# A change to a kernel

A Trainium2 kernel in Tile. Each change is traced through the code before it is run; then its result is given, and at the end why.

## The inputs

From the reference program:

~~~python
D_MODEL = 2048
BATCH = 1
SEQ = 256
DEPTH = 2
CHUNK = 64
PE_DIM = 256
EPS = 1e-6
RNN_WIDTH = 2048
RNN_BLOCKS = 16
RNN_BLOCK = 128
CONV_WIDTH = 4
LRU_C = 8.0
ATT_HEADS = 16
HEAD_DIM = 128
KV_HEADS = 4
ATT_WIDTH = 2048
KV_WIDTH = 512
IDX_HEADS = 16
IDX_DIM = 64
TOPK_MAX = 256
Q_BLOCK = 128
N_BUCKETS = 32
MAX_DISTANCE = 128
SG_CHUNK = 128
SG_GROUPS = 16
SG_GROUP = 128
SG_WIDTH = 2048
EVEN_SPLITS = (RNN_WIDTH, RNN_WIDTH, ATT_WIDTH, KV_WIDTH, KV_WIDTH, ATT_WIDTH, IDX_HEADS * IDX_DIM, IDX_DIM, IDX_HEADS)
EVEN_IN = 2 * RNN_WIDTH + 2 * ATT_WIDTH + 2 * KV_WIDTH + IDX_HEADS * IDX_DIM + IDX_DIM + IDX_HEADS
ODD_IN = 3 * SG_WIDTH
N_EVEN = (DEPTH + 1) // 2
N_ODD = DEPTH // 2
kernel_name = 'hybrid_rglru_dsa_sgu_trunk'
_first_inputs = setup_inputs
~~~

The reference program's inputs, by name, type and shape:

~~~text
x: float32 [1, 256, 2048]
p: float32 [2, 1, 256, 256]
norm_gain: float32 [2, 2048]
rel_bias: float32 [32, 16]
even_w_in: float32 [1, 2048, 10320]
conv_w: float32 [1, 4, 2048]
conv_b: float32 [1, 2048]
lru_w_r: float32 [1, 16, 128, 128]
lru_b_r: float32 [1, 16, 128]
lru_w_i: float32 [1, 16, 128, 128]
lru_b_i: float32 [1, 16, 128]
lru_lambda: float32 [1, 2048]
q_norm: float32 [1, 128]
k_norm: float32 [1, 128]
even_w_out: float32 [1, 4096, 2048]
odd_w_in: float32 [1, 2048, 6144]
sg_ln_g: float32 [1, 2048]
sg_ln_b: float32 [1, 2048]
sg_w_s: float32 [1, 16, 128, 128]
sg_b_s: float32 [1, 16, 128]
odd_w_out: float32 [1, 2048, 2048]
pe_w: float32 [2, 256, 2048]
pe_gate_norm: float32 [2, 2048]
pe_w_gate: float32 [2, 2048, 2048]
~~~

## The kernel

This version passes the check below. Parts that the changes do not touch are left out, as marked.

~~~python
from collections import deque
from contextlib import ExitStack
import concourse.bass as bass
import concourse.tile as tile
from concourse import mybir
from concourse._compat import with_exitstack
import concourse._compat as _compat
def _quiet(msg, *args, **kwargs):
    pass
_compat.warn_once_per_call_stack = _quiet
_compat.log.warn_once_per_call_stack = _quiet
bass.log.warn_once_per_call_stack = _quiet
F32 = mybir.dt.float32
F32R = mybir.dt.float32r
AF = mybir.ActivationFunctionType
OP = mybir.AluOpType
AX = mybir.AxisListType
PSUM = bass.MemoryType.PSUM
DRAM = bass.MemoryType.DRAM
T = 256
D = 2048
KT = 16
PAIRS = 8
H = 16
KV = 4
IH = 16
EPS = 1e-6
IDX_SCALE = (64 ** -0.5) * (16 ** -0.5)
NEG = -1e30
OUT_OF_RANGE = -3.0e38
TAKEN = -3.4e38
TAKEN_ABOVE = -3.39e38
GELU_C = 0.7978845608028654
GELU_A = 0.044715
C_NG = 0
C_PG = 32
C_CW = 64
C_CB = 128
C_BR = 144
C_BI = 160
C_LAM = 176
C_QN = 192
C_KN = 193
C_ALL = 194
N_BUCKET_COLS = 384
class Trunk:
    def __init__(self, ctx, tc, a):
        self.tc, self.nc, self.a = tc, tc.nc, a
        pool = lambda name, bufs, **k: ctx.enter_context(tc.tile_pool(name=name, bufs=bufs, **k))
        self.const = pool("const", 1)
        self.small = pool("small", 4)
        self.wraw = pool("wraw", 5)
        self.whl = pool("whl", 4)
        self.buf = pool("buf", 60)
        self.psg = pool("psg", 4, space=PSUM)
        self.psa = pool("psa", 4, space=PSUM)
        self.dram = pool("dram", 1, space=DRAM)
        self.loads, self.chunks = [], []
        self.bg = []
        self.n = 0
        self.done = set()
    def name(self, s):
        self.n += 1
        return f"{s}{self.n}"
    def t(self, shape=(128, 512), dt=F32, name="t"):
        return self.buf.tile(list(shape), dt, tag="b", name=self.name(name))
    def sm(self, shape, name="s"):
        return self.small.tile(shape, F32, tag="s" + "x".join(map(str, shape)), name=self.name(name))
    def kept(self, shape, name="c"):
        return self.const.tile(list(shape), F32, name=self.name(name))
    def pa(self, name="pa"):
        return self.psa.tile([128, 512], F32, tag="a", name=self.name(name))
    def pg(self, name="pg"):
        return self.psg.tile([128, 512], F32, tag="g", name=self.name(name))
    def spawn(self, gen, delay=0):
        self.bg.append([delay, gen])
    def advance(self):
        for e in list(self.bg):
            if e[0] > 0:
                e[0] -= 1
                continue
            try:
                step = next(e[1])
                e[0] = (step or 1) - 1
            except StopIteration:
                self.bg.remove(e)
    def until(self, *keys):
        while not all(k in self.done for k in keys):
            yield
    def load(self, ap, cols):
        self.loads.append((ap, cols))
        return len(self.loads) - 1
    def wl(self):
        i = self.wnext
        self.wnext += 1
        return self.load(self.a["w"][i], 2048)
    def issue_load(self, i):
        ap, cols = self.loads[i]
        raw = self.wraw.tile([128, 2048], F32, tag="raw", name=self.name("raw"))
        self.nc.sync.dma_start(raw[:, :cols], ap)
        self.raw[i] = raw
    def issue_split(self, j):
        nc = self.nc
        load, off, cols, _ = self.chunks[j]
        raw = self.raw[load][:, off:off + cols]
        hi = self.whl.tile([128, 1024], F32R, tag="hi", name=self.name("hi"))
        lo = self.whl.tile([128, 1024], F32R, tag="lo", name=self.name("lo"))
        nc.scalar.activation(hi[:, :cols], raw, AF.Copy)
        lo_ins = nc.vector.tensor_tensor(lo[:, :cols], raw, hi[:, :cols].bitcast(F32), op=OP.subtract)
        self.last_lo = lo_ins
        self.hl[j] = (hi, lo)
    def feed(self, j, ahead=2):
        while self.next_split < len(self.chunks) and self.next_split <= j + ahead:
            need = self.chunks[self.next_split][0]
            while self.next_load < len(self.loads) and self.next_load <= need + 1:
                self.issue_load(self.next_load)
                self.next_load += 1
            self.issue_split(self.next_split)
            self.next_split += 1
    def unit(self, loads, acts, post, n=512, per_load=2, nk=KT, bank=None):
        st = {}
        bank = bank or self.pg
        def mm(c):
            def f(hi, lo):
                if c == 0:
                    st["ps"] = [bank(), bank()]
                xs = acts()
                for t in range(2):
                    ts = slice(t * 128, (t + 1) * 128)
                    ps = st["ps"][t][:, :n]
                    for k in range(2):
                        kt = c * 2 + k
                        xh, xl = xs[kt // 2]
                        wh, wl = hi[:, k * n:(k + 1) * n], lo[:, k * n:(k + 1) * n]
                        xh, xl = xh[:, kt % 2, ts], xl[:, kt % 2, ts]
                        self.nc.tensor.matmul(ps, xh, wh, start=(kt == 0), stop=False)
                        self.nc.tensor.matmul(ps, xh, wl, start=False, stop=False)
                        self.last_mm = self.nc.tensor.matmul(ps, xl, wh, start=False, stop=(kt == nk - 1))
                if c == nk // 2 - 1:
                    post(st["ps"])
            return f
        for c in range(nk // 2):
            self.chunks.append((loads[c // per_load], (c % per_load) * 2 * n, 2 * n, mm(c)))
    def wunit(self, acts, post):
        self.unit([self.wl() for _ in range(4)], acts, post)
    def split(self, src, gain=None, scale=None):
        nc = self.nc
        hi = self.t(src.shape, F32R, "xh")
        lo = self.t(src.shape, F32R, "xl")
        if gain is not None:
            for s in range(2):
                g = gain[:, s:s + 1]
                nc.scalar.activation(hi[:, s], src[:, s], AF.Copy, scale=g)
                nc.vector.scalar_tensor_tensor(lo[:, s], src[:, s], g, hi[:, s].bitcast(F32),
                                               op0=OP.mult, op1=OP.subtract)
        elif scale is not None:
            nc.scalar.activation(hi, src, AF.Copy, scale=scale)
            nc.vector.scalar_tensor_tensor(lo, src, scale, hi.bitcast(F32), op0=OP.mult, op1=OP.subtract)
        else:
            nc.scalar.activation(hi, src, AF.Copy)
            nc.vector.tensor_tensor(lo, src, hi.bitcast(F32), op=OP.subtract)
        return hi, lo
    def fm(self, a0, a1, name="fm"):
        pt = self.pa(name)
        with self.tc.issue_after(self.last_mm.ins):
            for k in range(2):
                for t, x in ((0, a0), (1, a1)):
                    self.nc.tensor.transpose(pt[:, k * T + t * 128:k * T + (t + 1) * 128],
                                             x[:, k * 128:(k + 1) * 128], self.ident)
        return pt.rearrange("p (a b) -> p a b", a=2)
    def rms(self, ss, key):
        nc = self.nc
        m = self.sm([128, 2])
        nc.vector.tensor_reduce(m, ss, axis=AX.X, op=OP.add)
        nc.vector.tensor_scalar(m, m, 1.0 / D, EPS, op0=OP.mult, op1=OP.add)
        r = self.kept([128, 4], "r" + key)
        nc.gpsimd.tensor_tensor(r[:, 0:2], m, self.mhalf[:, 0:2], op=OP.pow)
        nc.gpsimd.tensor_scalar(r[:, 2:4], r[:, 0:2], 0.5, None, op0=OP.mult)
        self.r[key] = r
        self.done.add("r" + key)
    def rt(self, key, t):
        return self.r[key][:, t:t + 1]
    def rth(self, key, t):
        return self.r[key][:, 2 + t:3 + t]
    def consts(self):
        nc, a = self.nc, self.a
        self.cols = self.kept([128, C_ALL], "cols")
        nc.sync.dma_start(self.cols, a["cols"])
        self.ident = self.kept([128, 128], "ident")
        nc.gpsimd.dma_start(self.ident, a["ident"])
        self.mhalf = self.kept([128, 8], "mhalf")
        nc.gpsimd.memset(self.mhalf, -0.5)
        warm = self.kept([128, 8], "warm")
        nc.scalar.activation(warm, self.mhalf, AF.Tanh)
        self.r = {}
    def bias_table(self):
# ... lines 197 to 202 left out
        ps = self.pa("bt")
# ... lines 204 to 207 left out
        bd = self.bias_d = self.dram.tile([H, 128, 512], F32, name="bias_d")
# ... lines 209 to 212 left out
    def lru_params(self):
        nc = self.nc
        lam = self.cols[:, C_LAM:C_LAM + 16]
        sm = lambda: self.kept([128, 16], "lp")
        ab, e, w, w2, acc, den = sm(), sm(), sm(), sm(), sm(), sm()
        self.sp2, self.spm4 = sm(), sm()
        self.hbr, self.hbi = sm(), sm()
        nc.vector.scalar_tensor_tensor(ab, lam, -1.0, lam, op0=OP.mult, op1=OP.max)
        nc.vector.tensor_scalar(self.hbr, self.cols[:, C_BR:C_BR + 16], 0.5, None, op0=OP.mult)
        nc.vector.tensor_scalar(self.hbi, self.cols[:, C_BI:C_BI + 16], 0.5, None, op0=OP.mult)
        nc.scalar.activation(e, ab, AF.Exp, scale=-1.0)
        nc.vector.tensor_scalar(den, e, 2.0, None, op0=OP.add)
        nc.vector.reciprocal(den, den)
        nc.vector.tensor_tensor(w, e, den, op=OP.mult)
        nc.vector.tensor_tensor(w2, w, w, op=OP.mult)
        nc.vector.tensor_scalar(acc, w2, 1.0 / 17, 1.0 / 15, op0=OP.mult, op1=OP.add)
        for k in (13, 11, 9):
            nc.vector.tensor_tensor(acc, acc, w2, op=OP.mult)
            nc.vector.tensor_scalar(acc, acc, 1.0 / k, None, op0=OP.add)
        for k in (7, 5, 3, 1):
            nc.vector.tensor_tensor(acc, acc, w2, op=OP.mult)
            nc.vector.tensor_scalar(acc, acc, 1.0 / k, None, op0=OP.add)
        nc.vector.tensor_tensor(acc, acc, w, op=OP.mult)
        nc.vector.tensor_scalar(ab, lam, -1.0, 0.0, op0=OP.mult, op1=OP.max)
        nc.vector.scalar_tensor_tensor(acc, acc, 2.0, ab, op0=OP.mult, op1=OP.add)
        nc.vector.tensor_scalar(self.sp2, acc, 2.0, None, op0=OP.mult)
        nc.vector.tensor_scalar(self.spm4, acc, -4.0, None, op0=OP.mult)
    def idx_task(self, i, ps):
        nc = self.nc
        cp = lambda o, x: nc.scalar.activation(o, x, AF.Copy)
# ... lines 243 to 275 left out
    def iq_task(self, j):
# ... lines 277 to 279 left out
        pt = self.fm(self.iq[j // 2][0][:, o:o + T], self.iq[j // 2][1][:, o:o + T], "iqt")
# ... lines 281 to 284 left out
        for step in range(3):
# ... lines 286 to 295 left out
            if step < 2:
# ... lines 297 to 301 left out
                for i in range(2):
                    r = self.t([128, 384], name="rl")
                    nc.scalar.activation(r, ps[i][:, :384], AF.Relu)
                    rl.append((2 * step + i, r))
            if step == 1 and j < 3:
                self.spawn(self.iq_task(j + 1))
            yield 2
        if j == 3:
# ... lines 310 to 321 left out
        self.mb = self.kept([128, 384], "mb")
        nc.vector.tensor_scalar(self.mb, sc, TAKEN_ABOVE, NEG, op0=OP.is_gt, op1=OP.mult)
        self.done.add("mask")
    def evac(self, ps, key, name):
        out = []
        for t in range(2):
            x = self.t(name=name)
            self.nc.scalar.activation(x, ps[t], AF.Copy, scale=self.rt(key, t))
            out.append(x)
        return out
    def head_sums(self, xs, ss):
        sq = self.t([128, 128], name="sq")
        for t in range(2):
            for h in range(4):
                x = xs[t][:, h * 128:(h + 1) * 128]
                self.nc.vector.scalar_tensor_tensor(sq, x, 1.0, x, op0=OP.mult, op1=OP.mult, accum_out=ss[:, t, h:h + 1])
    def flat(self, x):
        return x.rearrange("p a b -> p (a b)")
    def k_task(self, ps):
        nc = self.nc
        yield from self.until("rx")
        ks = self.evac(ps, "x", "k")
        yield
        ss = self.sm([128, 2, 4])
        self.head_sums(ks, ss)
        yield
        rk = self.sm([128, 2, 4])
        nc.vector.tensor_scalar(rk, ss, 1.0 / 128, EPS, op0=OP.mult, op1=OP.add)
        nc.gpsimd.tensor_tensor(self.flat(rk), self.flat(rk), self.mhalf, op=OP.pow)
        yield
        for t in range(2):
# ... lines 353 to 364 left out
        self.done.add("k")
    def v_task(self, ps):
        self.v = self.evac(ps, "x", "v")
        self.done.add("v")
        yield
    def q_task(self, g, ps):
        nc = self.nc
        qs = self.evac(ps, "x", "q")
        yield
        ss = self.sm([128, 2, 4])
# ... lines 375 to 390 left out
    def head_pair(self, g, p, qT):
# ... lines 392 to 410 left out
        parts = ((0, 256, 1), (256, 384, 0))
# ... lines 412 to 458 left out
        yield
    def gb_task(self, g, ps):
        nc = self.nc
        out = []
        for t in range(2):
            th = self.t(name="gb")
            nc.scalar.activation(th, ps[t], AF.Tanh, scale=self.rth("x", t))
            nc.vector.scalar_tensor_tensor(th, th, 1.0, ps[t], op0=OP.add, op1=OP.mult)
            out.append(th)
        self.sgb[g] = out
        self.done.add(f"gb{g}")
        yield
    def ga_task(self, c, ps):
        nc = self.nc
        xs = self.evac(ps, "x", "ga")
# ... lines 474 to 480 left out
        for p in range(2):
# ... lines 482 to 484 left out
            yield 2
    def xa_task(self, c, ps):
        nc = self.nc
        xs = self.evac(ps, "x", "xa")
        yield 2
        st = [None, None]
# ... lines 491 to 500 left out
        for p, (a0, d, ti) in enumerate(st):
# ... lines 502 to 508 left out
            self.ya[j] = self.split(h)
    def lru_gates(self, j, xa, st, p):
        nc = self.nc
        col = lambda c: self.cols[:, c:c + 1]
# ... lines 513 to 523 left out
        wh, wl = self.split(w)
# ... lines 525 to 528 left out
        for gate, b in ((0, self.hbr), (1, self.hbi)):
# ... lines 530 to 536 left out
            for s in range(2):
                f = 2 * j + s
                nc.scalar.activation(x[:, s], pg[:, s * T:(s + 1) * T], AF.Tanh, bias=b[:, f:f + 1], scale=0.5)
            th.append(x)
        yield
        tr, ti = th
        d = self.t([128, 2, T], name="tt")
        a0 = self.t([128, 2, T], name="a0")
        for s in range(2):
            f = 2 * j + s
            nc.scalar.activation(d[:, s], tr[:, s], AF.Tanh, bias=self.sp2[:, f:f + 1], scale=self.sp2[:, f:f + 1])
            nc.scalar.activation(a0[:, s], tr[:, s], AF.Exp, bias=self.spm4[:, f:f + 1], scale=self.spm4[:, f:f + 1])
        nc.vector.scalar_tensor_tensor(ti, ti, 1.0, xc, op0=OP.add, op1=OP.mult)
        yield
        nc.vector.scalar_tensor_tensor(d, a0, 1.0, d, op0=OP.add, op1=OP.mult)
        nc.vector.tensor_scalar(a0, d, -1.0, 1.0, op0=OP.mult, op1=OP.add)
        nc.vector.scalar_tensor_tensor(d, d, 2.0, d, op0=OP.subtract, op1=OP.mult)
        nc.vector.tensor_scalar(d, d, 0.0, -0.25, op0=OP.min, op1=OP.mult)
        st[p] = (a0, d, ti)
    def squares(self, h, key, c, t):
        if c == 0 and t == 0:
            self.ss[key] = self.kept([128, 2, 4], "ss")
        j = self.t(name="junk")
        self.nc.scalar.activation(j, h, AF.Square, accum_out=self.ss[key][:, t, c:c + 1])
    def to_acts(self, hs, c, key, gain_col):
        for p in range(2):
            j = 2 * c + p
            o = p * T
            g = self.cols[:, gain_col + 2 * j:gain_col + 2 * j + 2]
            self.hs.setdefault(key, {})[j] = self.split(self.fm(hs[0][:, o:o + T], hs[1][:, o:o + T], "ht"), g)
        for t in range(2):
            self.squares(hs[t], key, c, t)
        if c == 3:
            self.rms(self.ss[key], key)
    def load_x(self, c, name="xr"):
        xs = []
        for t in range(2):
            x = self.t(name=name)
            self.nc.sync.dma_start(x, self.a["x"][t * 128:(t + 1) * 128, c * 512:(c + 1) * 512])
            xs.append(x)
        return xs
    def add_x_task(self, c, ps):
        xs = self.load_x(c)
        yield
        for t in range(2):
            self.nc.vector.tensor_tensor(xs[t], ps[t], xs[t], op=OP.add)
        self.h[c] = xs
    def add_h_task(self, c, layer, ps):
        hs = self.h[c]
        for t in range(2):
            self.nc.vector.tensor_tensor(hs[t], ps[t], hs[t], op=OP.add)
        self.to_acts(hs, c, f"g{layer}", C_PG + 16 * layer)
        yield
    def gate_task(self, c, layer, ps):
        nc = self.nc
        yield from self.until(f"rg{layer}")
        key = f"g{layer}"
        e = self.e.pop((layer, c))
        hs = self.h[c]
        last = layer == 1 and c == 3
        step = 256 if last else 512
        for t in range(2):
            z = self.t(name="z")
            for o in range(0, 512, step):
                s = slice(o, o + step)
                nc.scalar.activation(z[:, s], ps[t][:, s], AF.Tanh, scale=self.rth(key, t))
                nc.vector.scalar_tensor_tensor(z[:, s], z[:, s], 1.0, e[t][:, s], op0=OP.add, op1=OP.mult)
                nc.vector.scalar_tensor_tensor(hs[t][:, s], z[:, s], 0.5, hs[t][:, s], op0=OP.mult, op1=OP.add)
                if layer == 1:
                    nc.sync.dma_start(self.a["out"][t * 128:(t + 1) * 128, c * 512 + o:c * 512 + o + step], hs[t][:, s])
        if layer == 0:
            self.to_acts(hs, c, "o", C_NG + 16)
        yield
    def load_p(self, layer):
        p = self.t([128, 2, T], name="p")
        self.nc.gpsimd.dma_start(p, self.a["pT"][layer])
        yield 2
        self.pT[layer] = {0: self.split(p)}
    def gelu2(self, xs):
        nc = self.nc
        ys = []
        for x in xs:
            y = self.t(name="ge")
            nc.scalar.activation(y, x, AF.Square)
            nc.vector.scalar_tensor_tensor(y, y, 1.0 / GELU_A, x, op0=OP.add, op1=OP.mult)
            ys.append(y)
            yield
        for x, y in zip(xs, ys):
            nc.scalar.activation(y, y, AF.Tanh, scale=GELU_C * GELU_A)
            nc.vector.scalar_tensor_tensor(x, y, 1.0, x, op0=OP.add, op1=OP.mult)
            yield
    def ov_task(self, c, ps):
        nc = self.nc
        yield from self.until("ro")
        if c == 0:
            self.st = [self.kept([128, 4, 6], "bn") for t in range(2)]
        vs = self.evac(ps, "o", "v")
        yield from self.gelu2(vs)
        for t in range(2):
            nc.vector.bn_stats(self.st[t][:, c], vs[t])
            self.ov[c, t] = vs[t]
        yield
        if c == 3:
            yield from self.ln()
    def ln(self):
        nc = self.nc
        mv, sc = [], []
        for t in range(2):
            m = self.sm([128, 2])
            nc.vector.bn_aggr(m, self.flat(self.st[t]))
            v = self.sm([128, 2])
            nc.vector.tensor_scalar(v[:, 0:1], m[:, 1:2], 0.25, EPS, op0=OP.mult, op1=OP.add)
            nc.gpsimd.tensor_tensor(v[:, 1:2], v[:, 0:1], self.mhalf[:, 0:1], op=OP.pow)
            nc.vector.tensor_scalar(v[:, 1:2], v[:, 1:2], 0.5, None, op0=OP.mult)
            mv.append(m)
            sc.append(v)
        yield
        for c in range(4):
            g = self.t(name="lng")
            b = self.t(name="lnb")
            for x, src in ((g, "ln_g"), (b, "ln_b")):
                ap = self.a[src]
                nc.gpsimd.dma_start(x, bass.AP(tensor=ap.tensor, offset=ap.offset + c * 512, ap=[[0, 128], [1, 512]]))
            yield
            for t in range(2):
                v = self.ov[c, t]
                nc.vector.scalar_tensor_tensor(v, v, mv[t][:, 0:1], g, op0=OP.subtract, op1=OP.mult)
                nc.vector.scalar_tensor_tensor(v, v, sc[t][:, 1:2], b, op0=OP.mult, op1=OP.add)
                yield
            self.done.add(f"vn{c}")
    def odd_params(self):
        nc, a = self.nc, self.a
        self.bs = self.kept([128, 16], "bs")
        nc.gpsimd.dma_start(self.bs, a["b_s"])
        self.ws = []
        for i in range(4):
            w = self.t([128, 4, 128], name="ws")
            nc.gpsimd.dma_start(w, a["wsT"][i])
            nc.gpsimd.memset(w[64:128, :, 0:64], 0.0)
            self.ws.append(w)
            yield
    def ou_task(self, c, ps):
        us = self.evac(ps, "o", "u")
        yield from self.gelu2(us)
        self.u[c] = us
        self.done.add(f"u{c}")
    def mix_task(self, c):
        nc = self.nc
        yield from self.until(f"vn{c}", f"u{c}")
        for t in range(2):
            pm = self.pa("mix")
            for i in range(4):
                s = slice(i * 128, (i + 1) * 128)
                nc.tensor.matmul(pm[:, s], self.ws[c][:, i], self.ov[c, t][:, s], start=True, stop=True)
            u = self.u[c][t]
            for i in range(4):
                s = slice(i * 128, (i + 1) * 128)
                g = 4 * c + i
                nc.vector.scalar_tensor_tensor(u[:, s], pm[:, s], self.bs[:, g:g + 1], u[:, s], op0=OP.add, op1=OP.mult)
            yield
        self.done.add(f"mix{c}")
    def og_task(self, c, ps):
        nc = self.nc
        ys = []
        yield from self.until(f"mix{c}")
        for t in range(2):
            y = self.t(name="og")
            nc.scalar.activation(y, ps[t], AF.Tanh, scale=self.rth("o", t))
            nc.vector.scalar_tensor_tensor(y, y, 1.0, ps[t], op0=OP.add, op1=OP.mult)
            nc.vector.scalar_tensor_tensor(y, y, self.rt("o", t), self.u[c][t], op0=OP.mult, op1=OP.mult)
            ys.append(y)
        for p in range(2):
            o = p * T
            self.y[2 * c + p] = self.split(self.fm(ys[0][:, o:o + T], ys[1][:, o:o + T], "yt"), scale=0.25)
        yield
    def post(self, task, *args, delay=0):
        return lambda ps: self.spawn(task(*args, ps), delay)
    def gate_layer(self, layer):
        for c in range(4):
            self.unit([self.load(self.a["pe_w"][layer, c], 1024)], lambda: self.pT[layer],
                      lambda ps, c=c: self.e.__setitem__((layer, c), ps), per_load=1, nk=2, bank=self.pa)
            self.wunit(lambda: self.hs[f"g{layer}"], self.post(self.gate_task, c, layer))
    def program(self):
        nc, a = self.nc, self.a
        self.wnext = 0
        self.raw, self.hl = {}, {}
        self.next_load = self.next_split = 0
        self.rq, self.sgb, self.yb, self.sga, self.ya, self.ss = {}, {}, {}, {}, {}, {}
        self.h, self.hs, self.pT, self.e, self.ov, self.u, self.y = {}, {}, {}, {}, {}, {}, {}
        self.xs = {}
        xs = lambda: self.xs
        for i in range(3):
            step = 1 if i == 0 else 2
            loads = [self.load(a["idx_w"][i, :, o * 736:(o + step) * 736], 736 * step) for o in range(0, 8, step)]
            self.unit(loads, xs, self.post(self.idx_task, i), n=368, per_load=step)
        self.wunit(xs, self.post(self.k_task))
        self.wunit(xs, self.post(self.v_task))
        for g in range(4):
            self.wunit(xs, self.post(self.q_task, g))
            self.wunit(xs, self.post(self.gb_task, g))
        for c in range(4):
            self.wunit(xs, self.post(self.xa_task, c))
            self.wunit(xs, self.post(self.ga_task, c))
        for c in range(4):
            self.wunit(lambda: self.yb, self.post(self.add_x_task, c))
        for c in range(4):
            self.wunit(lambda: self.ya, self.post(self.add_h_task, c, 0))
        mark_e = len(self.chunks)
        self.gate_layer(0)
        mark_v = len(self.chunks)
        for c in range(4):
            self.wunit(lambda: self.hs["o"], self.post(self.ov_task, c))
        for c in range(4):
            self.wunit(lambda: self.hs["o"], self.post(self.ou_task, c))
        mark_g = len(self.chunks)
        for c in range(4):
            self.wunit(lambda: self.hs["o"], self.post(self.og_task, c))
        mark_o = len(self.chunks)
        for c in range(4):
            self.wunit(lambda: self.y, self.post(self.add_h_task, c, 1))
        self.gate_layer(1)
        at = {}
        for c in range(4):
            at.setdefault(mark_g - 4 + 8 * c, []).append(lambda c=c: self.mix_task(c))
        at.setdefault(mark_v + 16, []).append(self.odd_params)
        at.setdefault(mark_e - 8, []).append(lambda: self.load_p(0))
        at.setdefault(mark_o + 8, []).append(lambda: self.load_p(1))
        x = []
        def load_xt(j):
            t = self.t([128, 2, T], name="x")
            nc.sync.dma_start(t, a["xT"][:, 2 * j:2 * j + 2])
            x.append(t)
        with self.tc.manual_schedule():
            self.consts()
            self.issue_load(0)
            load_xt(0)
            self.issue_load(1)
            load_xt(1)
            self.issue_load(2)
            for j in range(2, PAIRS):
                load_xt(j)
            self.next_load = 3
            for j in range(PAIRS):
                g = self.cols[:, C_NG + 2 * j:C_NG + 2 * j + 2]
                if j in (0, 1, 3):
                    self.feed(-1, {0: 1, 1: 2, 3: 3}[j])
                self.xs[j] = self.split(x[j], g)
        def x_norm():
            for c in range(4):
                for t, v in enumerate(self.load_x(c, "xn")):
                    if t == 0:
                        self.squares(v, "x", c, t)
                    else:
                        nc.vector.scalar_tensor_tensor(v, v, 1.0, v, op0=OP.mult, op1=OP.mult,
                                                       accum_out=self.ss["x"][:, t, c:c + 1])
                yield
            self.rms(self.ss["x"], "x")
        self.spawn(x_norm(), 8)
        self.spawn(self.bias_table(), 8)
        for j in range(len(self.chunks)):
            if j == 96:
                with self.tc.issue_after(self.last_lo.ins):
                    self.lru_params()
            for mk in at.get(j, []):
                self.spawn(mk())
            self.feed(j)
            hi, lo = self.hl.pop(j)
            self.chunks[j][3](hi, lo)
            self.advance()
        while self.bg:
            self.advance()
@with_exitstack
def trunk(ctx, tc, a):
    Trunk(ctx, tc, a).program()
def _buckets():
    import numpy as np
    large = ((8, 8), (12, 9), (16, 10), (23, 11), (32, 12), (46, 13), (64, 14), (91, 15))
    oh = np.zeros((32, N_BUCKET_COLS), np.float32)
    for m in range(N_BUCKET_COLS):
        rel = m - 255
        n = abs(rel)
        b = n if n < 8 else [v for lo, v in large if n >= lo][-1]
        oh[b + (16 if rel > 0 else 0), m] = 1.0
    return oh
def _layout(i):
    import numpy as np
    c = lambda v: np.ascontiguousarray(np.asarray(v))
    def tm(w):
        n = w.shape[1] // 512
        return w.reshape(4, 4, 128, n, 512).transpose(3, 0, 2, 1, 4).reshape(n * 4, 128, 2048)
    colsf = lambda v: np.asarray(v).reshape(-1, 128).T
    we = np.asarray(i["even_w_in"])[0]
    wo = np.asarray(i["even_w_out"])[0]
    od = np.asarray(i["odd_w_in"])[0]
    oo = np.asarray(i["odd_w_out"])[0]
    wg = np.asarray(i["pe_w_gate"])
    o = np.cumsum([0, 2048, 2048, 2048, 512, 512, 2048, 1024, 64, 16])
    xa, ga, q, k, v, gb, iq, ik, iw = (we[:, o[n]:o[n + 1]] for n in range(9))
    parts = [tm(k), tm(v)]
    for b in range(4):
        s = slice(512 * b, 512 * (b + 1))
        parts += [tm(q[:, s]), tm(gb[:, s])]
    for b in range(4):
        s = slice(512 * b, 512 * (b + 1))
        parts += [tm(xa[:, s]), tm(ga[:, s])]
    parts += [tm(wo[2048:]), tm(wo[:2048]), tm(wg[0]), tm(od[:, 2048:4096]), tm(od[:, :2048]), tm(od[:, 4096:]),
              tm(oo), tm(wg[1])]
    idx = np.concatenate([ik, iw, iq], axis=1).reshape(KT, 128, 3, 368).transpose(2, 1, 0, 3).reshape(3, 128, KT * 368)
    pe = np.asarray(i["pe_w"]).reshape(2, 2, 128, 4, 512).transpose(0, 3, 2, 1, 4).reshape(2, 4, 128, 1024)
    cols = np.concatenate([colsf(i["norm_gain"]), colsf(i["pe_gate_norm"]), colsf(np.asarray(i["conv_w"])[0]),
                           colsf(i["conv_b"]), colsf(i["lru_b_r"]), colsf(i["lru_b_i"]), colsf(i["lru_lambda"]),
                           colsf(i["q_norm"]), colsf(i["k_norm"])], axis=1)
    lw = np.stack([np.asarray(i["lru_w_r"])[0], np.asarray(i["lru_w_i"])[0]]).reshape(2, PAIRS, 2, 128, 128)
    lw = lw.transpose(1, 3, 0, 2, 4).reshape(PAIRS, 128, 4, 128)
    wsT = np.asarray(i["sg_w_s"])[0].reshape(4, 4, 128, 128).transpose(0, 3, 1, 2)
    return {
        "w": np.concatenate(parts, axis=0),
        "idx_w": c(idx),
        "pe_w": c(pe),
        "cols": c(cols),
        "lru_w": c(lw),
        "wsT": c(wsT),
        "b_s": c(np.asarray(i["sg_b_s"])[0].T),
        "ln_g": c(np.asarray(i["sg_ln_g"])[0]),
        "ln_b": c(np.asarray(i["sg_ln_b"])[0]),
        "rel_bias": c(i["rel_bias"]),
        "x": c(np.asarray(i["x"])[0]),
        "xT": c(np.asarray(i["x"])[0].reshape(T, KT, 128).transpose(2, 1, 0)),
        "pT": c(np.asarray(i["p"])[:, 0].reshape(2, T, 2, 128).transpose(0, 3, 2, 1)),
        "ident": np.eye(128, dtype=np.float32),
        "onehot": _buckets(),
    }
def kernel(**inputs):
    import numpy as np
    import concourse.bacc as bacc
    from concourse.bass_utils import run_bass_kernel_spmd
    nc = bacc.Bacc("TRN2", target_bir_lowering=False, num_devices=1)
    arrays = _layout(inputs)
    a = {k: nc.dram_tensor("in_" + k, list(v.shape), F32, kind="ExternalInput").ap() for k, v in arrays.items()}
    a["out"] = nc.dram_tensor("out", [T, D], F32, kind="ExternalOutput").ap()
    with tile.TileContext(nc) as tc:
        trunk(tc, a)
    r = run_bass_kernel_spmd(nc, [{"in_" + k: v for k, v in arrays.items()}], core_ids=[0])
    return np.asarray(r.results[0]["out"]).reshape(1, T, D)
~~~

## The check

Each version is built for the chip and then run in the instruction-level simulator with its race detector on. The run must end, and the outputs must be finite and agree with the reference within bounds. A version can fail by a data race, a semaphore race, a deadlock, NaN or inf, wrong values, a read of memory that it has not written, or a refusal by the build. The simulator fills memory that was never written with NaN and refuses most reads of bytes that still belong to an earlier tile. Tile gives a tile its slot at its first write; tiles of one tag take their slots in the order in which the code first writes them, while other ready work may be reordered; a deadlock over slots is found when the kernel is built. The race detector takes semaphore waits and drains, with what follows from them, as order. Queue order serves between TensorE's matmuls and transposes, except in the row-tile case below; on another engine it does not order a compute instruction's write after an earlier compute instruction's read, whatever the distance. It also counts as data races, when nothing orders them, two engines on one PSUM bank and 32-partition quadrant, reads included; two matmuls from different row tiles of one tiling mode into one bank and quadrant; and two Pool instructions in which different Q7 cores both read or both write the same 16 partitions, the cores being counted from each operand's start partition. A wait on an engine's compute instruction covers its earlier compute instructions. Most reads of SBUF or PSUM bytes last written under another tensor's name are refused, padding included.

## Change 1, to the kernel above

~~~diff
--- before.py
+++ after.py
@@ -43,19 +43,28 @@
 C_KN = 193
 C_ALL = 194
 N_BUCKET_COLS = 384
+LOADS_AHEAD = 5
+class Chunk:
+    def __init__(self, ap, cols, mm, half=False):
+        self.ap, self.cols, self.mm, self.half = ap, cols, mm, half
+        self.prev = self.next = self.raw = self.hl = None
+        self.spawn = []
+    def follows(self, prev):
+        self.prev = prev
+        if prev is not None:
+            prev.next = self
 class Trunk:
     def __init__(self, ctx, tc, a):
         self.tc, self.nc, self.a = tc, tc.nc, a
         pool = lambda name, bufs, **k: ctx.enter_context(tc.tile_pool(name=name, bufs=bufs, **k))
         self.const = pool("const", 1)
         self.small = pool("small", 4)
-        self.wraw = pool("wraw", 5)
+        self.wraw = pool("wraw", 14)
         self.whl = pool("whl", 4)
-        self.buf = pool("buf", 60)
-        self.psg = pool("psg", 4, space=PSUM)
-        self.psa = pool("psa", 4, space=PSUM)
+        self.buf = pool("buf", 56)
+        self.ps = pool("ps", 8, space=PSUM)
         self.dram = pool("dram", 1, space=DRAM)
-        self.loads, self.chunks = [], []
+        self.chunks = []
         self.bg = []
         self.n = 0
         self.done = set()
@@ -69,9 +78,9 @@
     def kept(self, shape, name="c"):
         return self.const.tile(list(shape), F32, name=self.name(name))
     def pa(self, name="pa"):
-        return self.psa.tile([128, 512], F32, tag="a", name=self.name(name))
+        return self.ps.tile([128, 512], F32, tag="a", name=self.name(name))
     def pg(self, name="pg"):
-        return self.psg.tile([128, 512], F32, tag="g", name=self.name(name))
+        return self.ps.tile([128, 512], F32, tag="a", name=self.name(name))
     def spawn(self, gen, delay=0):
         self.bg.append([delay, gen])
     def advance(self):
@@ -87,37 +96,35 @@
     def until(self, *keys):
         while not all(k in self.done for k in keys):
             yield
-    def load(self, ap, cols):
-        self.loads.append((ap, cols))
-        return len(self.loads) - 1
     def wl(self):
         i = self.wnext
         self.wnext += 1
-        return self.load(self.a["w"][i], 2048)
-    def issue_load(self, i):
-        ap, cols = self.loads[i]
-        raw = self.wraw.tile([128, 2048], F32, tag="raw", name=self.name("raw"))
-        self.nc.sync.dma_start(raw[:, :cols], ap)
-        self.raw[i] = raw
+        return [self.a["w"][i, :, o:o + 1024] for o in (0, 1024)]
+    def issue_load(self, j):
+        c = self.chunks[j]
+        if c.prev is None:
+            c.raw = self.wraw.tile([128, 1024], F32, tag="raw", name=self.name("raw"))
+            self.nc.sync.dma_start(c.raw[:, :c.cols], c.ap)
     def issue_split(self, j):
         nc = self.nc
-        load, off, cols, _ = self.chunks[j]
-        raw = self.raw[load][:, off:off + cols]
+        c = self.chunks[j]
+        raw = c.raw[:, :c.cols]
         hi = self.whl.tile([128, 1024], F32R, tag="hi", name=self.name("hi"))
         lo = self.whl.tile([128, 1024], F32R, tag="lo", name=self.name("lo"))
-        nc.scalar.activation(hi[:, :cols], raw, AF.Copy)
-        lo_ins = nc.vector.tensor_tensor(lo[:, :cols], raw, hi[:, :cols].bitcast(F32), op=OP.subtract)
-        self.last_lo = lo_ins
-        self.hl[j] = (hi, lo)
+        nc.scalar.activation(hi[:, :c.cols], raw, AF.Copy)
+        self.last_lo = nc.vector.tensor_tensor(lo[:, :c.cols], raw, hi[:, :c.cols].bitcast(F32), op=OP.subtract)
+        c.hl = (hi, lo)
+        if c.next is not None:
+            c.next.raw = c.raw
+            nc.gpsimd.dma_start(c.raw, c.next.ap, accum_op=OP.add)
     def feed(self, j, ahead=2):
         while self.next_split < len(self.chunks) and self.next_split <= j + ahead:
-            need = self.chunks[self.next_split][0]
-            while self.next_load < len(self.loads) and self.next_load <= need + 1:
+            while self.next_load < len(self.chunks) and self.next_load <= self.next_split + LOADS_AHEAD:
                 self.issue_load(self.next_load)
                 self.next_load += 1
             self.issue_split(self.next_split)
             self.next_split += 1
-    def unit(self, loads, acts, post, n=512, per_load=2, nk=KT, bank=None):
+    def unit(self, aps, acts, post, n=512, nk=KT, bank=None):
         st = {}
         bank = bank or self.pg
         def mm(c):
@@ -139,10 +146,84 @@
                 if c == nk // 2 - 1:
                     post(st["ps"])
             return f
-        for c in range(nk // 2):
-            self.chunks.append((loads[c // per_load], (c % per_load) * 2 * n, 2 * n, mm(c)))
+        return [Chunk(aps[c], 2 * n, mm(c)) for c in range(nk // 2)]
     def wunit(self, acts, post):
-        self.unit([self.wl() for _ in range(4)], acts, post)
+        return self.unit(sum((self.wl() for _ in range(4)), []), acts, post)
+    def put(self, *lists):
+        for x in lists:
+            self.chunks += x
+    def spair(self, p, acts, sums, post):
+        nc = self.nc
+        blk = lambda b, c: self.a["w7"][p, b, c]
+        st = {}
+        x = lambda par, t: lambda j, i: acts()[j][i][:, par, t * 128:(t + 1) * 128]
+        z = lambda n: lambda j, i: sums()[j][i][:, n]
+        def first(b):
+            if st.get(b) is None:
+                st[b] = self.pg(b)
+                return True
+            return False
+        def mm(b, a, c):
+            def f(hi, lo):
+                new = first(b)
+                for k in range(2):
+                    j = 2 * c + k
+                    wh, wl = hi[:, k * 512:(k + 1) * 512], lo[:, k * 512:(k + 1) * 512]
+                    ah, al = a(j, 0), a(j, 1)
+                    nc.tensor.matmul(st[b], ah, wh, start=new and k == 0, stop=False, skip_group_check=True)
+                    nc.tensor.matmul(st[b], al, wh, start=False, stop=False, skip_group_check=True)
+                    self.last_mm = nc.tensor.matmul(st[b], ah, wl, start=False, stop=(c == 3 and k == 1),
+                                                    skip_group_check=True)
+                if c == 3:
+                    after[b].pop(0)()
+            return f
+        def z_p1():
+            st["p1"] = self.t(name="p1")
+            nc.scalar.activation(st["p1"], st["Z"], AF.Copy)
+        def z_p2():
+            st["c11"] = self.t(name="c11")
+            nc.scalar.activation(st["c11"], st["Z"], AF.Copy)
+        def v_p5():
+            st["c22"] = self.t(name="c22")
+            nc.vector.tensor_tensor(st["c22"], st["V"], st["p1"], op=OP.add)
+        def u_p6():
+            c = st["c12"] = self.t(name="c12")
+            nc.vector.tensor_tensor(c, st["U"], st["p1"], op=OP.add)
+            nc.vector.scalar_tensor_tensor(c, st["V"], -1.0, c, op0=OP.mult, op1=OP.subtract)
+        def u_p7():
+            nc.vector.scalar_tensor_tensor(st["c22"], st["U"], -1.0, st["c22"], op0=OP.mult, op1=OP.subtract)
+            post[1]([st["c12"], st["c22"]])
+        def u_p4():
+            nc.vector.tensor_tensor(st["p1"], st["U"], st["p1"], op=OP.add)
+            post[0]([st["c11"], st["p1"]])
+        after = {"Z": [z_p1, z_p2], "V": [v_p5, lambda: None], "U": [u_p6, u_p7, u_p4]}
+        out, chains = [], {}
+        for b, w, chain, a in (("Z", 0, 0, x(0, 0)), ("Z", 2, 1, x(1, 0)), ("V", 1, 0, z(1)), ("V", 3, 2, z(3)),
+                               ("U", 3, 0, z(2)), ("U", 1, 2, z(0)), ("U", 2, 0, x(1, 1))):
+            for c in range(4):
+                q = Chunk(blk(w, c), 1024, mm(b, a, c), half=c % 2 == 0)
+                q.follows(chains.get((chain, c)))
+                chains[chain, c] = q
+                out.append(q)
+        return out
+    def zip(self, cs, ss):
+        cs, out = list(cs), []
+        for i, q in enumerate(ss):
+            out.append(q)
+            if i % 2 and cs:
+                out.append(cs.pop(0))
+        self.chunks += out + cs
+    def sums(self, xg):
+        nc = self.nc
+        a11, a12, a21, a22 = xg[:, 0, 0:128], xg[:, 1, 0:128], xg[:, 0, 128:256], xg[:, 1, 128:256]
+        s = self.t([128, 4, 128], name="s")
+        nc.vector.tensor_tensor(s[:, 0], a11, a21, op=OP.subtract)
+        nc.vector.tensor_tensor(s[:, 1], a22, a21, op=OP.subtract)
+        nc.vector.scalar_tensor_tensor(s[:, 2], s[:, 1], -1.0, a11, op0=OP.mult, op1=OP.subtract)
+        nc.vector.tensor_tensor(s[:, 3], a22, a12, op=OP.subtract)
+        yield
+        nc.vector.tensor_tensor(s[:, 3], s[:, 3], s[:, 0], op=OP.add)
+        yield self.split(s)
     def split(self, src, gain=None, scale=None):
         nc = self.nc
         hi = self.t(src.shape, F32R, "xh")
@@ -563,11 +644,22 @@
             j = 2 * c + p
             o = p * T
             g = self.cols[:, gain_col + 2 * j:gain_col + 2 * j + 2]
-            self.hs.setdefault(key, {})[j] = self.split(self.fm(hs[0][:, o:o + T], hs[1][:, o:o + T], "ht"), g)
+            pt = self.fm(hs[0][:, o:o + T], hs[1][:, o:o + T], "ht")
+            self.hs.setdefault(key, {})[j] = self.split(pt, g)
+            if key in self.summed:
+                xg = self.t([128, 2, T], name="xg")
+                for s in range(2):
+                    self.nc.scalar.activation(xg[:, s], pt[:, s], AF.Copy, scale=g[:, s:s + 1])
+                self.spawn(self.sums_task(key, j, xg), 2)
         for t in range(2):
             self.squares(hs[t], key, c, t)
         if c == 3:
             self.rms(self.ss[key], key)
+    def sums_task(self, key, j, xg):
+        g = self.sums(xg)
+        next(g)
+        yield
+        self.ssum.setdefault(key, {})[j] = next(g)
     def load_x(self, c, name="xr"):
         xs = []
         for t in range(2):
@@ -713,54 +805,50 @@
         return lambda ps: self.spawn(task(*args, ps), delay)
     def gate_layer(self, layer):
         for c in range(4):
-            self.unit([self.load(self.a["pe_w"][layer, c], 1024)], lambda: self.pT[layer],
-                      lambda ps, c=c: self.e.__setitem__((layer, c), ps), per_load=1, nk=2, bank=self.pa)
-            self.wunit(lambda: self.hs[f"g{layer}"], self.post(self.gate_task, c, layer))
+            self.put(self.unit([self.a["pe_w"][layer, c]], lambda: self.pT[layer],
+                               lambda ps, c=c: self.e.__setitem__((layer, c), ps), nk=2, bank=self.pa))
+            self.put(self.wunit(lambda: self.hs[f"g{layer}"], self.post(self.gate_task, c, layer)))
     def program(self):
         nc, a = self.nc, self.a
         self.wnext = 0
-        self.raw, self.hl = {}, {}
         self.next_load = self.next_split = 0
         self.rq, self.sgb, self.yb, self.sga, self.ya, self.ss = {}, {}, {}, {}, {}, {}
         self.h, self.hs, self.pT, self.e, self.ov, self.u, self.y = {}, {}, {}, {}, {}, {}, {}
-        self.xs = {}
+        self.xs, self.ssum, self.summed = {}, {}, {"o"}
         xs = lambda: self.xs
         for i in range(3):
-            step = 1 if i == 0 else 2
-            loads = [self.load(a["idx_w"][i, :, o * 736:(o + step) * 736], 736 * step) for o in range(0, 8, step)]
-            self.unit(loads, xs, self.post(self.idx_task, i), n=368, per_load=step)
-        self.wunit(xs, self.post(self.k_task))
-        self.wunit(xs, self.post(self.v_task))
+            self.put(self.unit([a["idx_w"][i, :, o * 736:(o + 1) * 736] for o in range(8)], xs,
+                               self.post(self.idx_task, i), n=368))
+        wu = lambda acts, task, *args: self.put(self.wunit(acts, self.post(task, *args)))
+        wu(xs, self.k_task)
+        wu(xs, self.v_task)
         for g in range(4):
-            self.wunit(xs, self.post(self.q_task, g))
-            self.wunit(xs, self.post(self.gb_task, g))
+            wu(xs, self.q_task, g)
+            wu(xs, self.gb_task, g)
         for c in range(4):
-            self.wunit(xs, self.post(self.xa_task, c))
-            self.wunit(xs, self.post(self.ga_task, c))
+            wu(xs, self.xa_task, c)
+            wu(xs, self.ga_task, c)
         for c in range(4):
-            self.wunit(lambda: self.yb, self.post(self.add_x_task, c))
+            wu(lambda: self.yb, self.add_x_task, c)
         for c in range(4):
-            self.wunit(lambda: self.ya, self.post(self.add_h_task, c, 0))
-        mark_e = len(self.chunks)
+            wu(lambda: self.ya, self.add_h_task, c, 0)
+        self.chunks[-8].spawn.append(lambda: self.load_p(0))
         self.gate_layer(0)
-        mark_v = len(self.chunks)
+        hs, so = lambda: self.hs["o"], lambda: self.ssum["o"]
+        ov = sum((self.wunit(hs, self.post(self.ov_task, c)) for c in range(4)), [])
+        og = sum((self.wunit(hs, self.post(self.og_task, c)) for c in range(2)), [])
+        ov[16].spawn.append(self.odd_params)
         for c in range(4):
-            self.wunit(lambda: self.hs["o"], self.post(self.ov_task, c))
+            ov[-4].spawn.append(lambda c=c: self.mix_task(c))
+        pair = lambda p, task, c: self.spair(p, hs, so, [self.post(task, c), self.post(task, c + 1)])
+        lead = 6
+        self.put(ov[:lead])
+        self.zip(ov[lead:] + og, pair(0, self.ou_task, 0) + pair(1, self.ou_task, 2) + pair(2, self.og_task, 2))
+        n = len(self.chunks)
         for c in range(4):
-            self.wunit(lambda: self.hs["o"], self.post(self.ou_task, c))
-        mark_g = len(self.chunks)
-        for c in range(4):
-            self.wunit(lambda: self.hs["o"], self.post(self.og_task, c))
-        mark_o = len(self.chunks)
-        for c in range(4):
-            self.wunit(lambda: self.y, self.post(self.add_h_task, c, 1))
+            wu(lambda: self.y, self.add_h_task, c, 1)
+        self.chunks[n + 8].spawn.append(lambda: self.load_p(1))
         self.gate_layer(1)
-        at = {}
-        for c in range(4):
-            at.setdefault(mark_g - 4 + 8 * c, []).append(lambda c=c: self.mix_task(c))
-        at.setdefault(mark_v + 16, []).append(self.odd_params)
-        at.setdefault(mark_e - 8, []).append(lambda: self.load_p(0))
-        at.setdefault(mark_o + 8, []).append(lambda: self.load_p(1))
         x = []
         def load_xt(j):
             t = self.t([128, 2, T], name="x")
@@ -797,12 +885,13 @@
             if j == 96:
                 with self.tc.issue_after(self.last_lo.ins):
                     self.lru_params()
-            for mk in at.get(j, []):
+            c = self.chunks[j]
+            for mk in c.spawn:
                 self.spawn(mk())
             self.feed(j)
-            hi, lo = self.hl.pop(j)
-            self.chunks[j][3](hi, lo)
-            self.advance()
+            c.mm(*c.hl)
+            if not c.half:
+                self.advance()
         while self.bg:
             self.advance()
 @with_exitstack
@@ -839,8 +928,10 @@
     for b in range(4):
         s = slice(512 * b, 512 * (b + 1))
         parts += [tm(xa[:, s]), tm(ga[:, s])]
-    parts += [tm(wo[2048:]), tm(wo[:2048]), tm(wg[0]), tm(od[:, 2048:4096]), tm(od[:, :2048]), tm(od[:, 4096:]),
-              tm(oo), tm(wg[1])]
+    ov, ou, og = od[:, 2048:4096], od[:, :2048], od[:, 4096:]
+    parts += [tm(wo[2048:]), tm(wo[:2048]), tm(wg[0]), tm(ov), tm(og[:, :1024]), tm(oo), tm(wg[1])]
+    seven = lambda w: w.reshape(4, 2, 2, 128, 2, 512).transpose(2, 4, 0, 3, 1, 5).reshape(4, 4, 128, 1024)
+    w7 = np.stack([seven(w) for w in (ou[:, :1024], ou[:, 1024:], og[:, 1024:])])
     idx = np.concatenate([ik, iw, iq], axis=1).reshape(KT, 128, 3, 368).transpose(2, 1, 0, 3).reshape(3, 128, KT * 368)
     pe = np.asarray(i["pe_w"]).reshape(2, 2, 128, 4, 512).transpose(0, 3, 2, 1, 4).reshape(2, 4, 128, 1024)
     cols = np.concatenate([colsf(i["norm_gain"]), colsf(i["pe_gate_norm"]), colsf(np.asarray(i["conv_w"])[0]),
@@ -851,6 +942,7 @@
     wsT = np.asarray(i["sg_w_s"])[0].reshape(4, 4, 128, 128).transpose(0, 3, 1, 2)
     return {
         "w": np.concatenate(parts, axis=0),
+        "w7": c(w7),
         "idx_w": c(idx),
         "pe_w": c(pe),
         "cols": c(cols),
~~~

### Trace

1. The diff, hunk by hunk.
 - `LOADS_AHEAD`, `Chunk`: Python bookkeeping for load, accumulate chain, multiply and spawns.
 - Pools: `wraw` 5 → 14, `buf` 60 → 56, `psg`/`psa` merged into `ps` (8 banks, tag `a`).
 - `load`/`issue_load`/`issue_split`/`feed`: raw tiles become [128,1024]. A chained chunk gets its weights through a Pool `dma_start(..., accum_op=OP.add)` into the same raw tile.
 - `unit`, `wunit`, `put`, `spair`, `zip`, `sums`: seven-product block multiply in banks Z, V, U. It adds `buf` tiles p1, c11, c22, c12, s and its split.
 - `to_acts`, `sums_task`: tiles xg and `ssum["o"]`.
 - `program`: new chunk order and spawns. The loop skips `advance` on `half` chunks.
 - `_layout`: `w7` added, `w` shortened.

2. Is the algebra right? `seven` gives block b = 2*parity + column half, so 0..3 = B11, B12, B21, B22. z0 = A11-A21, z1 = A22-A21, z2 = A21-A22-A11, z3 = A22-A12+A11-A21. Chain 0 holds B11, then +B12, +B22, +B21; chain 2 holds B22, then +B12; chain 1 holds B21.
 - Z = A11B11 + A12B21 = C11.
 - c12 = -(V1+V2+U1+P1) leaves A11B12 + A12B22.
 - c22 = -(U1+U2+V1+P1) leaves A21B12 + A22B22.
 - The last p1 is U1+U2+U3+P1 = A21B11 + A22B21.
All four blocks are right, and `post[0]` and `post[1]` receive the token halves in order.

3. PSUM flags. `start=new and k == 0` is true once per bank, since `first` returns True only on creation. Each of Z, V, U fills its own bank, so no other group's `first_mm` clears its bits. A later product with `start=False` adds where the bit is set, which is the accumulation rule of the Trainium skill's PSUM page. Reads between products are on tiles whose order Tile keeps. Each `scalar_tensor_tensor` has at most one PSUM input. Closed.

4. Accumulating DMA. The Trainium skill's DMA page says accumulation needs the GpSimd queue, and that an earlier DMA on the same bytes must be waited for. Here `nc.gpsimd` issues it in F32 to F32. It writes `c.raw` after both split reads, and those reads waited for the previous write, so the ordering follows from the tile's dependencies. Destination elements are named once. Closed.

5. Raw slots. Loads run 5 chunks ahead. In one pair chain 0 holds 4 slots from item 0 to 24..27, and chain 2 holds 4 from 12..15 to 20..23. At item 20 that is 8, plus about 2 plain chunks in the window: 10 of 14. At item 4 it is 4 + 4 of chain 1 + 2. No excess.

6. PSUM slots. In the zipped region at most two of Z, V, U are live (V and U in items 16..19). The plain unit adds 2, and `fm` or `mix` adds 1: 5 of 8. Elsewhere the code order is the old one, which fitted 4 + 4. Closed.

7. Python keys. `gate_task(3, 0)` runs in the advance after its last chunk, so `ro` and `hs["o"][6..7]` exist. `sums_task` with delay 2 finishes some four advances later, while V starts after 6 ov chunks and 8 pair items. The zip has 84 pair items and 26 + 16 = 42 plain ones, so `og_task(1)` is posted on the last item and runs in that advance, provided mix1 is done. Closed.

8. SBUF bytes. Raw 56 KiB, whl 32 KiB, buf 112 KiB: 200 KiB against 192 before, with about 208 usable. Printed `const` tiles come to roughly 4 KiB, but some lie in left-out code, so the total cannot be formed.

9. Does tag `b` fit 56 slots? Each tile is one slot and stays live until its last reader. In the zipped region:
 - `hs["o"]`: 8 pairs × (hi, lo) = 16, read by the og units and by pair 2.
 - `ssum["o"]`: `yield self.split(s)` gives 8 × 2 = 16, read through `z(n)` in every pair, pair 2 included.
 - `self.h`: 4 × 2 = 8, read by `add_h_task(c, 1)`.
 - `ws`: 4, spawned at `ov[16]` (zip plain index 10), read only in `mix_task`.
This is 44 slots before any ov, u or pair temporary.

10. First trips of the zip. ov unit 0 ends at plain index 1 and unit 1 at 9 (pair item 20), so `self.ov` holds 4 tiles that live until `mix_task`. Pair 0 posts `ou_task(1)` at item 23 and `ou_task(0)` at 27: u holds 4, live until og. Total 44 + 4 + 4 = 52.

11. Middle trip. Pair 1 begins at item 28. p1 is written at item 31 (53) and c11 at 35 (54). ov unit 2 ends at plain index 17, after item 35, and its `evac` writes 2 (56). `gelu2` then asks for `y = self.t(name="ge")`: the 57th. Every one of the 56 has a reader later in the code: p1 and c11 in pair 1's later posts, ov in `bn_stats`, `ln` and mix, u in og, the rest as in step 9.

12. Could mix or ln have released something first? `ln` runs only at `c == 3`, after ov unit 3 at plain index 25 (item 51). `mix_task` needs `vn{c}` from `ln`. So neither ov nor ws can be freed at item 35. Reordering does not help: tiles of the tag are first written in code order, and the releases come from work that itself needs tiles behind the blocked one (c22, c12, the next ov, `lng`).

13. Last trip. Around item 55 the count is worse: 44 + 8 ov + 8 u = 60 with no temporary. Small miscounts of the temporaries do not alter the finding. The old program, without `ssum`, held at most 16 + 8 + 8 + 6 + 4 = 42 of these tiles there, in 60 slots.

14. Weighing. Algebra, PSUM flags, accumulating DMAs and the raw and PSUM pools close. The `buf` demand exceeds 56 on every schedule, so the slot wait should form a cycle that the build finds before any value is computed. A space refusal is only possible, through unseen constants. The forecast is a deadlock over tag `b`.

Verdict before the run: it deadlocks (chance of passing: 6 in 100).

### Result

The version deadlocked.

~~~text
DeadlockException: Deadlock detected!
Tile ge1704_8068 (needed by I-8069, InstActivation from kernel.py::712) is waiting for a slot of tag 'b' of pool 'buf' (bufs=56); all of that tag's slots are held by c111698_8043, p11683_7964, u1636_7754, u1637_7756, u1660_7862, u1661_7864, v1544_7318, v1545_7320, v1615_7669, v1616_7671, v1702_8064, v1703_8066, ws1629_7723, ws1635_7751, ws1642_7781, ws1650_7811, xh1338_6385, xh1342_6399, xh1366_6500, xh1368_6505, xh1388_6612, xh1392_6626, xh1415_6726, xh1417_6731, xh1437_6838, xh1441_6852, xh1464_6952, xh1466_6957, xh1486_7064, xh1490_7078, xh1513_7182, xh1515_7187, xl1339_6386, xl1343_6400, x [cut]
Tile raw1766_8381 (needed by I-8382, InstDMACopy from kernel.py::107) is waiting for a slot of tag 'raw' of pool 'wraw' (bufs=14); all of that tag's slots are held by raw1639_7761, raw1644_7787, raw1651_7816, raw1654_7836, raw1699_8045, raw1705_8071, raw1713_8100, raw1718_8123, raw1721_8135, raw1729_8181, raw1736_8221, raw1744_8262, raw1751_8302, raw1759_8343.
Tile hi1734_8211 (needed by I-8213, InstActivation from kernel.py::114) is waiting for a slot of tag 'hi' of pool 'whl' (bufs=4); all of that tag's slots are held by hi1722_8137, hi1725_8152, hi1730_8183, hi1732_8194.
If the tiles on a line above must be live at the same time, raise bufs= for their tag or give some of them another tag.
  line 969, in kernel: with tile.TileContext(nc) as tc:
~~~

## Trying a fix

Step 11 found this: `ge1704_8068` wants a slot of tag `b` (`bufs=56`) while c11, p1, u, v, `ws` and the `xh`/`xl` pairs hold them; the list is cut. The `raw` and `hi` lines follow from it. The idle `self.h` tiles can leave SBUF.

~~~diff
--- before.py
+++ after.py
@@ -60,7 +60,7 @@
         self.const = pool("const", 1)
         self.small = pool("small", 4)
-        self.wraw = pool("wraw", 14)
+        self.wraw = pool("wraw", 11)
         self.whl = pool("whl", 4)
-        self.buf = pool("buf", 56)
+        self.buf = pool("buf", 60)
         self.ps = pool("ps", 8, space=PSUM)
         self.dram = pool("dram", 1, space=DRAM)
@@ -675,4 +675,11 @@
         self.h[c] = xs
     def add_h_task(self, c, layer, ps):
+        if layer == 1:
+            xs = []
+            for t in range(2):
+                x = self.t(name="hr")
+                self.nc.sync.dma_start(x, self.hd[c][t * 128:(t + 1) * 128, :])
+                xs.append(x)
+            self.h[c] = xs
         hs = self.h[c]
         for t in range(2):
@@ -698,4 +705,8 @@
                     nc.sync.dma_start(self.a["out"][t * 128:(t + 1) * 128, c * 512 + o:c * 512 + o + step], hs[t][:, s])
         if layer == 0:
+            hd = self.dram.tile([256, 512], F32, name=self.name("hd"))
+            for t in range(2):
+                nc.sync.dma_start(hd[t * 128:(t + 1) * 128, :], hs[t])
+            self.hd[c] = hd
             self.to_acts(hs, c, "o", C_NG + 16)
         yield
@@ -816,4 +827,5 @@
         self.h, self.hs, self.pT, self.e, self.ov, self.u, self.y = {}, {}, {}, {}, {}, {}, {}
         self.xs, self.ssum, self.summed = {}, {}, {"o"}
+        self.hd = {}
         xs = lambda: self.xs
         for i in range(3):
~~~

Parking `self.h` in DRAM frees 8 slots. Around item 59 the residents are 16 + 16 + 4 + 8 + 8 = 52, and the temporaries lift this to about 56 of 60. Raw needs 10 of 11. SBUF takes 44 + 32 + 120 = 196 KiB, below the failing version's 200. The risks are a miscounted temporary, the DRAM tile's form, unseen constants, or a later fault such as a race or wrong values that the deadlock hid. Chance of passing: 72 in 100.

The patched version passed the check.

The run confirms that the schedule closes and the values are right in the check; the patched version was not run on a chip. The patch cures the fault: `self.h` leaves tag `b` while idle, and the tag has four slots more. It gives up three raw slots and adds a store and a reload. `add_h_task(c, 1)` now waits for its reload while its two PSUM banks stay held. No run tested parking, `buf` 60 or `wraw` 11 alone.

## Why change 1 failed

A slot of a tag is freed only after the last use of its tile. If every holder's last use waits on the blocked tile or on work whose own tiles come after it, the build refuses the order. The message and `self.t`, which puts all these tiles under tag `b`, give the rule. Before the change these lines were protected by the absence of `ssum` and by 60 slots, of which these long-lived tiles held at most 42 at the comparable point.

On a chip. The build stops while the instructions are being ordered, so no program exists and nothing reaches a chip.

The trace in hindsight. The forecast was right. Step 11 decided it by naming the allocation that fails, and step 12 supplied the missing release.

Step 10 is false in "unit 1 at 9 (pair item 20)": `zip` pops after odd items, so plain index 9 follows item 19. Step 7 is false in "V starts after 6 ov chunks and 8 pair items": `zip` puts 4 more ov chunks before item 8, so 10 come first, which only gives `sums_task` more time. Neither moves the `b` count. Step 8 left the SBUF total open because of unseen constants; the patched version, at 196 KiB for the same three pools, was accepted.

To carry over. When a change adds long-lived tiles to a shared tag, takes slots from it or interleaves work whose consumer comes later, list every holder at each allocation and ask which release can precede the next one in code order.
